# A change to a kernel

A Trainium2 kernel in Tile. Each change is traced through the code before it is run; then its result is given, and at the end why.

## The inputs

From the reference program:

~~~python
D_MODEL = 1024
BATCH = 1
SEQ = 1024
DEPTH = 1
DEC_BATCH = 1
DEC_SEQ = 2048
PAST_LEN = 128
D_MIX = 2 * D_MODEL
D_FOURIER = D_MIX // 4
N_FGROUPS = 8
F_GROUP = D_FOURIER // N_FGROUPS
D_SSM = D_MIX - D_FOURIER
HEAD_DIM = 64
N_HEADS = D_SSM // HEAD_DIM
N_BC_GROUPS = 4
HEADS_PER_GROUP = N_HEADS // N_BC_GROUPS
D_STATE = 128
D_CONV = 5
CONV_PAD = D_CONV // 2
CONV_DIM = D_SSM + 2 * N_BC_GROUPS * D_STATE
CHUNK = 128
D_PLE = 256
D_IN_PROJ = 2 * D_FOURIER + D_SSM + CONV_DIM + 2 * N_HEADS
EPS = 1e-6
kernel_name = 'hybrid_fnet_ssd_bidir_encoder'
_drawn_inputs = setup_inputs
def setup_inputs(seed: int = 0) -> dict:
    key = jax.random.key(seed)
    ks = jax.random.split(key, 20)
    nrm = jax.random.normal
    return {
        'x_prompt': nrm(ks[0], (BATCH, SEQ, D_MODEL), jnp.float32),
        'x_sample': nrm(ks[1], (DEC_BATCH, DEC_SEQ, D_MODEL), jnp.float32),
        'p_prompt': nrm(ks[2], (DEPTH, BATCH, SEQ, D_PLE), jnp.float32),
        'p_sample': nrm(ks[3], (DEPTH, DEC_BATCH, DEC_SEQ, D_PLE), jnp.float32),
        'norm_w': 1.0 + 0.02 * nrm(ks[4], (DEPTH, D_MODEL), jnp.float32),
        'w_in': nrm(ks[5], (DEPTH, D_MODEL, D_IN_PROJ), jnp.float32) * D_MODEL ** -0.5,
        'w_fmix': nrm(ks[6], (DEPTH, N_FGROUPS, F_GROUP, F_GROUP), jnp.float32) * F_GROUP ** -0.5,
        'conv_w': nrm(ks[7], (DEPTH, D_CONV, CONV_DIM), jnp.float32) * D_CONV ** -0.5,
        'conv_b': 0.02 * nrm(ks[8], (DEPTH, CONV_DIM), jnp.float32),
        'a_log_f': jnp.log(jax.random.uniform(ks[9], (DEPTH, N_HEADS), jnp.float32, 1.0, 16.0)),
        'a_log_b': jnp.log(jax.random.uniform(ks[10], (DEPTH, N_HEADS), jnp.float32, 1.0, 16.0)),
        'dt_bias_f': _dt_bias(ks[11]),
        'dt_bias_b': _dt_bias(ks[12]),
        'd_skip': 1.0 + 0.1 * nrm(ks[13], (DEPTH, N_HEADS), jnp.float32),
        'ssd_norm_w': 1.0 + 0.02 * nrm(ks[14], (DEPTH, D_SSM), jnp.float32),
        'w_out': nrm(ks[15], (DEPTH, D_MIX, D_MODEL), jnp.float32) * D_MIX ** -0.5,
        'w_ple_in': nrm(ks[16], (DEPTH, D_PLE, D_MODEL), jnp.float32) * D_PLE ** -0.5,
        'w_ple_gate': nrm(ks[17], (DEPTH, D_MODEL, D_MODEL), jnp.float32) * D_MODEL ** -0.5,
        'final_norm_w': 1.0 + 0.02 * nrm(ks[18], (D_MODEL,), jnp.float32),
    }
def setup_inputs(seed=0):
    import zlib
    import numpy as np
    out = dict(_drawn_inputs(seed))
    spreads = {}
    factors = {'norm_w': 3.143,
     'conv_b': 9.105,
     'ssd_norm_w': 16.015,
     'final_norm_w': 8.399,
     'd_skip': 8.0}
    for name, (base, spread) in spreads.items():
        noise = np.random.default_rng([zlib.crc32(name.encode()), seed]).standard_normal(out[name].shape)
        drawn = base * np.exp(spread * noise) if base else spread * noise
        out[name] = __import__('jax').numpy.asarray(drawn.astype(out[name].dtype))
    for name, factor in factors.items():
        out[name] = (out[name] * factor).astype(out[name].dtype)
    return out
~~~

## The kernel

This version passes the check below. Parts that the changes do not touch are left out, as marked.

~~~python
import math
from contextlib import ExitStack
import concourse.bass as bass
import concourse.tile as tile
from concourse import mybir
from concourse.masks import make_identity
from concourse._compat import with_exitstack
F32 = mybir.dt.float32
F32R = mybir.dt.float32r
BF16 = mybir.dt.bfloat16
AF = mybir.ActivationFunctionType
ALU = mybir.AluOpType
AX = mybir.AxisListType
PSUM = bass.MemoryType.PSUM
DRAM = bass.MemoryType.DRAM
P = 128
DM = 1024
KT = DM // P
TB = 1024
NCH = TB // P
NU = 12
NG = 4
NF = 4
C_ZF, C_UF, C_ZS, C_X = 0, 512, 1024, 2560
C_B, C_C, C_DT = C_X + 1536, C_X + 2048, C_X + 2560
EPS = 1e-6
NEG = -1.0e30
BLOCKS = [
# ... lines 29 to 32 left out
SB = 342
TS = 114
def fourier_place(f):
    return 8 * (f // 2) + 4 * (f % 2)
def unit_place(u):
    g, j = divmod(u, 3)
    return 8 * (g // 2) + 4 * (g % 2) + 1 + j
@with_exitstack
def tile_hybrid_encoder(ctx: ExitStack, tc: tile.TileContext, a):
    nc = tc.nc
    V, S, G, T = nc.vector, nc.scalar, nc.gpsimd, nc.tensor
    const = ctx.enter_context(tc.tile_pool(name="const", bufs=1))
    dram = ctx.enter_context(tc.tile_pool(name="dram", bufs=1, space=DRAM))
    def col(t):
        return t.unsqueeze(len(t.shape))
    Yd = [dram.tile([P, 16, TB], F32, name=f"Yd{i}") for i in range(3)]
    UFd = [dram.tile([P, NF, n], F32, name=f"UFd{i}") for i, n in enumerate((1024, 2048))]
    ZFd = [dram.tile([P, NF, n], F32, name=f"ZFd{i}") for i, n in enumerate((1024, 2048))]
    ROWd = [dram.tile([NCH, 64, P], F32, name=f"ROWd{i}") for i in range(3)]
    EXPd = [dram.tile([NCH, 64, P], F32, name=f"EXPd{i}") for i in range(3)]
    ZSd = dram.tile([P, NU, TB], F32, name="ZSd")
    CTd = dram.tile([P, NG, TB], F32, name="CTd")
    HFd = dram.tile([P, NU, P], F32, name="HFd")
    HBd = dram.tile([P, NU, P], F32, name="HBd")
    WSd = [dram.tile([P, 7, 4, 512], F32, name=f"WSd{i}") for i in range(3)]
    PLd = dram.tile([P, 2, DM], F32, name="PLd")
    Hd = [dram.tile([P, DM], F32, name=f"Hd{i}") for i in range(24)]
    ident = const.tile([P, P], F32, name="ident")
    make_identity(nc, ident)
    ones = const.tile([P, P], F32, name="ones")
    V.memset(ones, 1.0)
    ones_r = const.tile([P, P], F32R, name="ones_r")
    S.copy(ones_r, ones)
    snw = const.tile([P, NU], F32, name="snw")
    eps = const.tile([P, 1], F32, name="eps")
    V.memset(eps, EPS)
    eps4 = const.tile([P, 1], F32, name="eps4")
    V.memset(eps4, 4.0 * EPS)
    def bcast_rows(src, n):
        return src.partition_broadcast(n)
    with ExitStack() as ph:
        up = ph.enter_context(tc.tile_pool(name="up", bufs=1))
        wp = ph.enter_context(tc.tile_pool(name="wp", bufs=2))
        t4 = ph.enter_context(tc.tile_pool(name="t4", bufs=6))
        cp = ph.enter_context(tc.tile_pool(name="cp", bufs=1))
        gp = ph.enter_context(tc.tile_pool(name="gp", bufs=2))
        sp = ph.enter_context(tc.tile_pool(name="sp", bufs=2))
        dp = ph.enter_context(tc.tile_pool(name="dp", bufs=1))
        pp = ph.enter_context(tc.tile_pool(name="pp", bufs=3, space=PSUM))
        bg = ph.enter_context(tc.tile_pool(name="bg", bufs=5, space=PSUM))
        def bank(shape, name):
            return bg.tile(shape, F32, tag="bg", name=name)
        rstd = {}
        def load_x(b, i, eng=nc.sync):
            n = min(TS, b["w"] - i * TS)
            xt = t4.tile([P, DM], F32, tag="t4", name="xt")
            r0 = b["l0"] + i * TS
            eng.dma_start(xt[:n, :], a["x"][b["seq"]][r0:r0 + n, :])
            return xt, n
        nwb = cp.tile([P, DM], F32, name="nwb")
        tri = cp.tile([P, 2, P], F32, name="tri")
        cvr = sp.tile([120, P], F32, tag="y0", name="cvr")
        cvt = cp.tile([P, 120], F32, name="cvt")
        snr = sp.tile([NU, P], F32, tag="y0", name="snr")
        d24 = sp.tile([P, 24], F32, tag="y1", bufs=1, name="d24")
        dsk = cp.tile([P, NU], F32, name="dsk")
        dtb = cp.tile([P, 1], F32, name="dtb")
        elt = cp.tile([P, NCH, NU], F32, name="elt")
        arep = cp.tile([P, 64], F32, name="arep")
        def small_constants():
            nc.sync.dma_start(tri, a["tri"].rearrange("k p c -> p k c"))
            nc.sync.dma_start(cvr[0:100, :], a["conv_w"][0].rearrange("k (t p) -> (k t) p", p=P))
            nc.sync.dma_start(cvr[100:120, :], a["conv_b"][0].rearrange("(t p) -> t p", p=P))
            pcv = bank([P, 120], "pcv")
            T.transpose(out=pcv, in_=cvr, identity=ident[:120, :120])
            V.tensor_scalar(cvt, pcv, 0.5, None, op0=ALU.mult)
            nc.sync.dma_start(snr, a["ssd_norm_w"][0].rearrange("(t p) -> t p", p=P))
            psn = bank([P, NU], "psn")
            T.transpose(out=psn, in_=snr, identity=ident[:NU, :NU])
            V.tensor_copy(snw, psn)
            nc.sync.dma_start(d24, bcast_rows(a["d_skip"][0], P))
            V.tensor_copy(dsk[0:64, :], d24[0:64, 0:24:2])
            V.tensor_copy(dsk[64:128, :], d24[64:128, 1:24:2])
            V.memset(dtb, 0.0)
            nc.sync.dma_start(dtb[0:24, :], col(a["dt_bias_f"][0]))
            nc.sync.dma_start(dtb[32:56, :], col(a["dt_bias_b"][0]))
            V.memset(arep, 0.0)
            nc.sync.dma_start(arep[:, 0:24], bcast_rows(a["a_log_f"][0], P))
            nc.sync.dma_start(arep[:, 32:56], bcast_rows(a["a_log_b"][0], P))
        w_in = a["w_in"][0]
        wdt = cp.tile([P, KT, 2, 64], F32R, name="wdt")
        def dt_weights_in():
            wdr = t4.tile([P, KT, 64], F32, tag="t4", name="wdr")
            V.memset(wdr, 0.0)
            for d in range(2):
                nc.sync.dma_start(
                    wdr[:, :, 32 * d:32 * d + 24],
                    w_in[:, C_DT + 24 * d:C_DT + 24 * (d + 1)].rearrange("(k p) c -> p k c", p=P))
            return wdr
        def dt_weights(wdr):
            S.copy(wdt[:, :, 0, :], wdr)
            V.tensor_tensor(wdt[:, :, 1, :], wdr, wdt[:, :, 0, :].bitcast(F32), op=ALU.subtract)
        def weights_in(c0):
            raw = wp.tile([P, KT, P], F32, tag="wr", bufs=1, name="wr")
            nc.sync.dma_start(raw, w_in[:, c0:c0 + P].rearrange("(k p) c -> p k c", p=P))
            return raw
        def weights_split(raw):
            wh = wp.tile([P, KT, P], F32R, tag="wh", name="wh")
            wl = wp.tile([P, KT, P], F32R, tag="wl", name="wl")
            S.copy(wh, raw)
            G.tensor_tensor(wl, raw, wh.bitcast(F32), op=ALU.subtract)
            return wh, wl
        def weight_sums(i, s0):
# ... lines 146 to 149 left out
            def load():
                t["wb"] = wb = t4.tile([P, 2, 2, 256], F32, tag="t4", name="wb")
                for r in range(2):
                    row = 4 * r + k if m == 2 else 2 * m + r if k == 0 else NF + us[r]
                    nc.sync.dma_start(wb[:, r], w[row * P:(row + 1) * P, :].rearrange(
                        "p (c x) -> p c x", c=2)[:, :, q * 256:q * 256 + 256])
            def scale():
                for r in range(2):
                    if us[r] is not None:
                        S.mul(t["wb"][:, r], t["wb"][:, r], snw[:, us[r]:us[r] + 1])
            def sums(first):
                wb = t["wb"]
                if first:
                    t["ws"] = ws = t4.tile([P, 4, 256], F32, tag="t4", name="ws")
                    G.tensor_tensor(ws[:, 1], wb[:, 0, 1], wb[:, 0, 0], op=ALU.subtract)
                    G.tensor_tensor(ws[:, 0], wb[:, 1, 1], ws[:, 1], op=ALU.subtract)
                else:
                    ws = t["ws"]
                    G.tensor_tensor(ws[:, 2], wb[:, 1, 1], wb[:, 0, 1], op=ALU.subtract)
                    G.tensor_tensor(ws[:, 3], wb[:, 1, 0], ws[:, 0], op=ALU.subtract)
            def store():
                wb, ws = t["wb"], t["ws"]
                qs = slice(q * 256, q * 256 + 256)
                nc.sync.dma_start(WSd[m][:, 0:2, k, qs], wb[:, :, 0, :])
                nc.sync.dma_start(WSd[m][:, 6, k, qs], wb[:, 1, 1, :])
                nc.sync.dma_start(WSd[m][:, 2:6, k, qs], ws)
# ... lines 176 to 180 left out
        U = {}
        def x_normed(b, i, xn):
            xt, n = xn
            if b["n"] == "P":
                junk = sp.tile([P, DM], BF16, tag="R0", bufs=3, name="junk")
                ss = sp.tile([P, 1], F32, tag="ss", name="ss")
                S.activation(junk[:n, :], xt[:n, :], AF.Square, accum_out=ss[:n, :])
                S.activation(ss[:n, :], ss[:n, :], AF.Sqrt, bias=eps[:n, :], scale=1.0 / DM)
                V.reciprocal(ss[:n, :], ss[:n, :])
                rs = ss[:n, :]
            else:
                rs = rstd[b["n"]][:n, i:i + 1]
            V.scalar_tensor_tensor(xt[:n, :], xt[:n, :], rs, nwb[:n, :], op0=ALU.mult, op1=ALU.mult)
        def x_turned(b, i, xn):
            xt, n = xn
            si = i // 3
            if i % 3 == 0:
                U[b["n"], si] = (up.tile([P, KT, SB], F32R, tag=f"uh{si}", name=f"uh{si}"),
                                 up.tile([P, KT, SB], F32R, tag=f"ul{si}", name=f"ul{si}"))
            uh, ul = U[b["n"], si]
            o = i % 3 * TS
            for k4 in range(0, KT, 4):
# ... lines 203 to 208 left out
                V.tensor_tensor(ul[:, k4:k4 + 4, o:o + n], pt[:, :, :n], hs.bitcast(F32), op=ALU.subtract)
        def gate(dst, v):
            S.activation(dst, v, AF.Tanh, scale=0.5)
            V.scalar_tensor_tensor(dst, dst, 1.0, v, op0=ALU.add, op1=ALU.mult)
        before, behind_, slot = {}, {}, [0]
        def pre(s_, fn, *args):
            assert s_ >= slot[0], (s_, slot[0])
            before.setdefault(s_, []).append((fn, args))
        def post(s_, fn, *args):
            assert s_ >= slot[0], (s_, slot[0])
            behind_.setdefault(s_, []).append((fn, args))
        def step(piece=None):
            for fn, args in before.pop(slot[0], []):
                fn(*args)
            if piece is not None:
                piece()
            for fn, args in behind_.pop(slot[0], []):
                fn(*args)
            slot[0] += 1
        class Block:
            def __init__(self, bi):
                self.bi, self.b = bi, BLOCKS[bi]
                self.first_f = self.b["n"] in ("P", "S1")
                W = self.b["w"]
                self.sbs = [(i * SB, min(SB, W - i * SB)) for i in range(3)]
            def own(self, c0, n):
                off = self.b["off"]
                lo, hi = max(c0, off), min(c0 + n, off + TB)
                return slice(lo - c0, hi - c0), slice(lo - off, hi - off)
            def entered(self, d, c):
                return c < NCH - 1 if d else c > 0 or not self.first_f
        class Job:
            def __init__(self, B, kind, i):
                self.B, self.kind, self.i = B, kind, i
                self.c0 = {"C": C_C, "B": C_B, "x": C_X, "z": C_ZS, "uf": C_UF, "zf": C_ZF, "dt": None}[kind]
                if self.c0 is not None:
                    self.c0 += i * P
                self.dst = None
            def load(self):
                self.raw = weights_in(self.c0)
            def split(self):
                self.w = weights_split(self.raw)
            def begin(self):
                b, k = self.B.b, self.kind
                if k in "CBx":
                    raw = self.dst = t4.tile([P, TB + 4], F32, tag="t4", name="raw")
# ... lines 255 to 258 left out
                elif k == "z":
                    self.dst = gp.tile([P, TB], F32, tag="zT", name="zT")
                elif k == "dt":
                    self.dst = gp.tile([P, TB], F32, tag="xT", name="dv")
                else:
                    self.dst = t4.tile([P, TB], F32, tag="t4", name="ft")
            def piece(self, si):
# ... lines 266 to 270 left out
                ps = pp.tile([P, 512], F32, tag="proj", name="ps")
# ... lines 272 to 287 left out
                if k in "CBx":
                    q = B.b["pad"] + c0
                    S.copy(self.dst[:, q:q + n], ps[:, :n])
                elif k == "dt":
                    S.activation(self.dst[:, d_], ps[:, s_], AF.Identity, bias=dtb)
                elif k == "uf":
                    S.copy(self.dst[:, d_], ps[:, s_])
                else:
                    gate(self.dst[:, d_], ps[:, s_])
                if si == 2:
                    self.end()
            def end(self):
                B, k, i, s_ = self.B, self.kind, self.i, slot[0]
                if k == "C":
                    B.CT[i] = CT = gp.tile([P, TB], F32, tag="CT", name="CT")
                    conv(16 + i, self.dst, CT, s_ + (2 if i else 4))
                    if B.b["n"] == "S1":
                        pre(s_ + 9, nc.sync.dma_start, CTd[:, i, :], CT)
                elif k == "B":
                    B.BT[i] = BT = t4.tile([P, TB], F32, tag="t4", name="BT")
                    conv(12 + i, self.dst, BT, s_ + (2 if i else 5))
                elif k == "x":
                    B.units[i].xT = xT = gp.tile([P, TB], F32, tag="xT", name="xT")
                    conv(i, self.dst, xT, s_ + 2)
                elif k == "z":
                    B.units[i].zT = self.dst
                elif k in ("uf", "zf"):
                    t0 = B.b["t0"]
                    pre(s_ + 2, nc.sync.dma_start, (UFd if k == "uf" else ZFd)[B.b["seq"]][:, i, t0:t0 + TB], self.dst)
                else:
                    B.dv = self.dst
        def conv(ct, raw, dst, s_):
            def taps(ks):
                for k in ks:
                    V.scalar_tensor_tensor(dst, raw[:, k:k + TB], cvt[:, 20 * k + ct:20 * k + ct + 1], dst,
                                           op0=ALU.mult, op1=ALU.add)
            def centre():
                S.activation(dst, raw[:, 2:2 + TB], AF.Identity, bias=cvt[:, 100 + ct:101 + ct],
                             scale=cvt[:, 40 + ct:41 + ct])
            def silu():
                S.activation(raw[:, 0:TB], dst, AF.Tanh)
                V.scalar_tensor_tensor(dst, raw[:, 0:TB], 1.0, dst, op0=ALU.add, op1=ALU.mult)
            pre(s_ - 1, centre)
            pre(s_, taps, (0, 1))
            pre(s_ + 1, taps, (3, 4))
            pre(s_ + 2, silu)
        def to_tokens(src, dst, c4, o=None):
            pt = bank([P, 4, P], "ptt")
            for c in range(4):
                T.transpose(out=pt[:, c, :], in_=src[:, (c4 + c) * P:(c4 + c + 1) * P], identity=ident)
            o = c4 if o is None else o
            S.copy(dst[:, o:o + 4, :], pt)
        def dt_turned(B):
            B.pv = sp.tile([P, NCH, 64], F32, tag="xw", name="pv")
            for c4 in range(0, NCH, 4):
                pt = bank([P, 4, P], "ptd")
                for c in range(4):
                    T.transpose(out=pt[:, c, :], in_=B.dv[:, (c4 + c) * P:(c4 + c + 1) * P], identity=ident)
                S.copy(B.pv[:, c4:c4 + 4, :], pt[:, :, 0:64])
                V.tensor_tensor(B.pv[:, c4:c4 + 4, :], pt[:, :, 64:128], B.pv[:, c4:c4 + 4, :], op=ALU.add)
        def dt_softplus(B, part):
            pv = B.pv
            if part:
# ... lines 351 to 356 left out
                B.atm = atm = sp.tile([P, NCH, 64], F32, tag="xw", name="atm")
                V.tensor_tensor(atm, dtm, arep.unsqueeze(1).broadcast_to([P, NCH, 64]), op=ALU.mult)
                return
            dtm = sp.tile([P, NCH, 64], F32, tag="R1", bufs=3, name="dtm")
            dmx = sp.tile([P, NCH, 64], F32, tag="R0", bufs=3, name="dmx")
            de = sp.tile([P, NCH, 64], F32, tag="R0", bufs=3, name="de")
            dz = sp.tile([P, NCH, 64], F32, tag="R1", bufs=3, name="dz")
# ... lines 364 to 374 left out
        def dt_sums(B):
            atm, dtm = B.atm, B.dtm
            B.acs = acs = sp.tile([P, NCH, 64], F32, tag="y0", name="acs")
# ... lines 378 to 385 left out
            B.cd = cd = dp.tile([P, NCH, 64], F32, tag="cd", name="cd")
            S.activation(cd, ptot, AF.Exp)
            B.wd = wd = dp.tile([P, NCH, 64], F32, tag="wd", name="wd")
# ... lines 389 to 391 left out
            B.lb = lb = dp.tile([P, NCH, 64], F32, tag="lb", name="lb")
# ... lines 393 to 395 left out
        def dt_rows(B):
            rows = sp.tile([64, NCH, P], F32, tag="H1", bufs=1, name="rows")
            erow = sp.tile([64, NCH, P], F32, tag="H0", bufs=1, name="erow")
            for c4 in range(0, NCH, 4):
                prw = bank([64, 4, P], "prw")
                for c in range(4):
                    T.transpose(out=prw[:, c, :], in_=B.acs[:, c4 + c, :], identity=ident)
                S.copy(rows[:, c4:c4 + 4, :], prw)
                S.activation(erow[:, c4:c4 + 4, :], prw, AF.Exp)
            B.rows, B.erow = rows, erow
        def dt_out(B):
            nc.sync.dma_start(ROWd[B.bi].rearrange("c h l -> h c l"), B.rows)
            nc.sync.dma_start(EXPd[B.bi].rearrange("c h l -> h c l"), B.erow)
            if B.b["n"] == "S1":
                V.memset(elt, 1.0)
                for c in range(NCH - 2, -1, -1):
                    for h in range(2):
                        e = slice(h * 64, h * 64 + 64)
                        V.tensor_tensor(elt[e, c, :], elt[e, c + 1, :], B.cd[e, c + 1, 32 + h:56:2], op=ALU.mult)
        def group_tokens(B, g, c4):
            if c4 == 0:
                B.Bm[g] = gp.tile([P, NCH, P], F32, tag="Bm", name="Bm")
            to_tokens(B.BT[g], B.Bm[g], c4)
        def group_cb(B, g, c4):
            if c4 == 0:
                B.cb[g] = gp.tile([P, NCH, P], F32, tag="cb", bufs=1, name="cb")
            pc = bank([P, 4, P], "pc")
            for c in range(4):
                sl = slice((c4 + c) * P, (c4 + c + 1) * P)
                T.matmul(pc[:, c, :], lhsT=B.BT[g][:, sl], rhs=B.CT[g][:, sl], start=True, stop=True)
            S.copy(B.cb[g][:, c4:c4 + 4, :], pc)
        class Unit:
            def __init__(self, B, u):
                self.B, self.u, self.g = B, u, u // 3
            def tokens(self, c4):
                self.xm[c4] = xm = gp.tile([P, 4, P], F32, tag="xm", bufs=3, name="xm")
                to_tokens(self.xT, xm, c4, 0)
            def rows_in(self, p):
                B, u, cc = self.B, self.u, 2 * p
                self.R[p] = []
                for d in range(2):
                    hc = 32 * d + 2 * u
                    R = sp.tile([P, 2, 2, P], F32, tag=f"R{d}", bufs=3, name=f"R{d}")
                    nc.sync.dma_start(
                        R.rearrange("p c h l -> p c (h l)"),
                        bcast_rows(ROWd[B.bi][cc:cc + 2, hc:hc + 2, :].rearrange("c h l -> c (h l)"), P))
                    self.R[p].append(R)
            def rows_cut(self, p):
                for d, R in enumerate(self.R[p]):
                    sgn = 1 if d == 0 else -1
                    G.affine_select(
                        out=R.rearrange("p c h l -> p (c h) l"), in_=R.rearrange("p c h l -> p (c h) l"),
                        pattern=[[0, 4], [sgn, P]], compare_op=ALU.is_ge, fill=NEG, base=0,
                        channel_multiplier=-sgn)
            def rows_exp(self, p):
                for d, R in enumerate(self.R[p]):
                    hc = 32 * d + 2 * self.u
                    for c in range(2):
                        for h in range(2):
                            S.activation(R[:, c, h, :], R[:, c, h, :], AF.Exp,
                                         bias=self.B.lb[:, 2 * p + c, hc + h:hc + h + 1])
            def rows_joined(self, p):
                E = self.R[p]
                V.tensor_tensor(E[0], E[0], E[1], op=ALU.add)
                V.tensor_tensor(E[0], E[0],
                                self.B.cb[self.g][:, 2 * p:2 * p + 2, :].unsqueeze(2).broadcast_to([P, 2, 2, P]),
                                op=ALU.mult)
            def diag(self, p):
# ... lines 464 to 471 left out
                if p % 2:
                    self.y[c4] = y = sp.tile([P, 4, P], F32, tag="y0", name="y")
# ... lines 474 to 476 left out
            def weighted(self, d, c4):
                hc = 32 * d + 2 * self.u
                xw = sp.tile([P, 4, 2, 64], F32, tag="xw", name="xw")
                G.tensor_tensor(
                    xw, self.xm[c4].rearrange("p c (h e) -> p c h e", h=2),
                    col(self.B.wd[:, c4:c4 + 4, hc:hc + 2]).broadcast_to([P, 4, 2, 64]), op=ALU.mult)
                self.xw[d, c4] = xw
            def states(self, d, c4):
                B, u, b = self.B, self.u, self.B.b
                if c4 == 4 * d:
                    self.H[d] = sp.tile([P, NCH, P], F32, tag=f"H{d}", bufs=1, name=f"H{d}")
                    if not B.first_f and d == 0:
                        V.tensor_copy(self.H[0][:, 0, :], self.hfirst)
                if (d, c4) == (0, 0):
                    self.hend = sp.tile([P, P], F32, tag="hend", bufs=1, name="hend")
# ... lines 492 to 514 left out
            def state_in(self):
                if not self.B.first_f:
                    self.hfirst = sp.tile([P, P], F32, tag="hfirst", bufs=1, name="hfirst")
                    nc.sync.dma_start(self.hfirst, HFd[:, self.u, :])
            def decays(self, d, c4):
                hc = 32 * d + 2 * self.u
                er = sp.tile([P, 4, P], F32, tag=f"er{d}", bufs=2, name=f"er{d}")
                for h in range(2):
                    nc.sync.dma_start(er[h * 64:h * 64 + 64],
                                      bcast_rows(EXPd[self.B.bi][c4:c4 + 4, hc + h, :], 64))
                self.er[d, c4] = er
            def across(self, c4):
# ... lines 527 to 529 left out
                for d in (1, 0):
# ... lines 531 to 536 left out
                    t = sp.tile([P, 4, P], F32, tag="y1", bufs=1, name="yt")
                    V.tensor_tensor(t[:, cr], po[:, cr], self.er[d, c4][:, cr], op=ALU.mult)
                    V.tensor_tensor(y[:, cr], y[:, cr], t[:, cr], op=ALU.add)
            def gated(self, c4):
                yf = self.y[c4].rearrange("p c l -> p (c l)")
                zT, tk = self.zT, slice(c4 * P, (c4 + 4) * P)
                G.tensor_tensor(yf, yf, zT[:, tk], op=ALU.mult)
                if self.B.b["n"] == "S1":
                    er_b = self.er[1, c4]
                    G.tensor_tensor(er_b, er_b, col(elt[:, c4:c4 + 4, self.u]).broadcast_to([P, 4, P]), op=ALU.mult)
                    G.tensor_tensor(zT[:, tk], er_b.rearrange("p c l -> p (c l)"), zT[:, tk], op=ALU.mult)
            def out(self, c4):
                tk = slice(c4 * P, (c4 + 4) * P)
                nc.sync.dma_start(Yd[self.B.bi][:, unit_place(self.u), tk], self.y[c4].rearrange("p c l -> p (c l)"))
                if self.B.b["n"] == "S1":
                    nc.sync.dma_start(ZSd[:, self.u, tk], self.zT[:, tk])
            def plan(self, s0):
                B, g = self.B, self.g
                self.y, self.xw, self.er, self.H, self.R, self.xm = {}, {}, {}, {}, {}, {}
                if self.u % 3 == 0:
                    for k, s_ in enumerate((1, 3) if g else (4, 5)):
                        post(s0 + s_, group_tokens, B, g, 4 * k)
                    for k, s_ in enumerate((6, 7)):
                        post(s0 + s_, group_cb, B, g, 4 * k)
                for p in range(4):
                    s_ = s0 + 4 + 2 * p
                    pre(s_, self.rows_in, p)
                    pre(s_ + 2, self.rows_cut, p)
                    pre(s_ + 3, self.rows_exp, p)
                    pre(s_ + 4, self.rows_joined, p)
                    post(s_ + 5, self.diag, p)
                post(s0 + 7, self.tokens, 0)
                pre(s0 + 8, self.weighted, 0, 0)
                post(s0 + 8, self.tokens, 4)
                pre(s0 + 6, self.state_in)
                pre(s0 + 9, self.weighted, 1, 4)
                post(s0 + 9, self.states, 0, 0)
                pre(s0 + 10, self.weighted, 0, 4)
                post(s0 + 10, self.states, 1, 4)
                pre(s0 + 11, self.weighted, 1, 0)
                post(s0 + 11, self.states, 0, 4)
                post(s0 + 12, self.states, 1, 0)
                for d in (1, 0):
                    pre(s0 + 11, self.decays, d, 0)
                    pre(s0 + 13, self.decays, d, 4)
                post(s0 + 14, self.across, 0)
                pre(s0 + 16, self.gated, 0)
                pre(s0 + 17, self.out, 0)
                post(s0 + 16, self.across, 4)
                pre(s0 + 18, self.gated, 4)
                pre(s0 + 19, self.out, 4)
        def norm_piece(b, i):
            if i == 0:
                rstd[b["n"]] = dp.tile([P, 9], F32, tag="ss", bufs=1, name="ss")
                V.memset(rstd[b["n"]], 1.0)
            xn = load_x(b, i)
            pre(slot[0] + 2, norm_sum, b, i, xn)
        def norm_sum(b, i, xn):
            xt, n = xn
            ss = rstd[b["n"]]
            S.activation(xt[:n, :], xt[:n, :], AF.Square, accum_out=ss[:n, i:i + 1])
            if i == 8:
                S.activation(ss, ss, AF.Sqrt, bias=eps, scale=1.0 / DM)
                V.reciprocal(ss, ss)
        def ple_weights():
            nc.sync.dma_start(PLd, a["w_ple_in"][0].rearrange("(k p) c -> p k c", p=P))
        rows_ = []
        blocks = [Block(bi) for bi in range(3)]
        for B in blocks:
            J = lambda k, i=0: Job(B, k, i)
            B.CT, B.BT, B.Bm, B.cb = {}, {}, {}, {}
            B.units = [Unit(B, u) for u in range(NU)]
            rows_.append((B, [J("dt"), J("C"), J("B")], "first"))
            rows_.append((B, [J("uf", 0)], None))
            others = {0: J("C", 1), 1: J("B", 1), 2: J("zf", 0), 3: J("C", 2), 4: J("B", 2), 5: J("uf", 1),
                      6: J("C", 3), 7: J("B", 3), 8: J("zf", 1), 9: J("uf", 2), 10: J("zf", 2)}
            for u in range(NU):
                rows_.append((B, [J("x", u)], u))
                rows_.append((B, [J("z", u)], None))
                if u in others:
                    rows_.append((B, [others[u]], None))
            rows_.append((B, [J("uf", 3), J("zf", 3)], "last"))
        n_, coming = 0, []
        for _, js, _ in rows_:
            for k, j in enumerate(js):
                j.last = n_ + 2 * len(js) + k
                if j.c0 is not None:
                    coming.append(j)
            n_ += 3 * len(js)
        coming[0].split_at = coming[1].split_at = -1
        for m in range(2, len(coming)):
            j, k = coming[m], coming[m - 1]
            j.split_at = max(coming[m - 2].last + 1, k.split_at + 2)
            pre(k.split_at + 1, j.load)
            pre(j.split_at, j.split)
        xs = {}
        def x_in(b, i):
            xs[b["n"], i] = load_x(b, i)
        def x_norm(b, i):
            x_normed(b, i, xs[b["n"], i])
        def x_turn(b, i):
            x_turned(b, i, xs.pop((b["n"], i)))
        def decay_rates():
            S.activation(arep, arep, AF.Exp)
            V.tensor_scalar(arep, arep, -1.0, None, op0=ALU.mult)
        with tc.manual_schedule():
            b0 = BLOCKS[0]
            x_in(b0, 0)
            nc.sync.dma_start(nwb, bcast_rows(a["norm_w"][0], P))
            for i in range(1, 3):
                x_in(b0, i)
            wdr = dt_weights_in()
            coming[0].load()
            for i in range(3):
                x_norm(b0, i)
                x_turn(b0, i)
            dt_weights(wdr)
            coming[0].split()
            coming[1].load()
            coming[1].split()
            small_constants()
            for i in range(3, 9):
                pre(max(0, i - 4), x_in, b0, i)
                pre(i - 3, x_norm, b0, i)
                post(i - 3, x_turn, b0, i)
            pre(7, decay_rates)
            for B, js, what in rows_:
                bi, s0 = B.bi, slot[0]
                if what == "first":
                    post(s0 + 7, dt_turned, B)
                    pre(s0 + 8, dt_softplus, B, 0)
                    pre(s0 + 9, dt_softplus, B, 1)
                    post(s0 + 12, dt_sums, B)
                    post(s0 + 14, dt_rows, B)
                    pre(s0 + 16, dt_out, B)
                elif what == "last" and bi < 2:
                    b = BLOCKS[bi + 1]
                    for i, s_ in enumerate((2, 3, 4, 4, 5, 6, 8, 9, 10)):
                        pre(s0 + s_ - (2 if i < 2 else 3), x_in, b, i)
                        pre(s0 + s_, x_norm, b, i)
                        post(s0 + s_, x_turn, b, i)
                elif isinstance(what, int):
                    B.units[what].plan(s0)
# ... lines 680 to 691 left out
    R_ = dict(side="right", reuse_waits="tile")
    L_ = dict(side="left", reuse_waits="tile")
    ox = ctx.enter_context(tc.tile_pool(name="ox", bufs=1, **L_))
    wa = ctx.enter_context(tc.tile_pool(name="wa", bufs=1, **L_))
    NAMES = ("P1", "P2", "P6", "P5", "P7", "P4", "P3")
    def weight_tiles(pool, name):
        return [pool.tile([P, 4, 512], F32R, tag=f"w{x}{name}", name=f"w{x}{name}") for x in "hl"]
    first_w = {}
    def product_weights(m, names, W):
        for name in names:
            pool = wa if name in NAMES[:3] else wb
            wh, wl = first_w.pop(name, None) or weight_tiles(pool, name)
            raw = wl.bitcast(F32)
            ld = nc.sync.dma_start(raw, WSd[m][:, NAMES.index(name)])
            for k in range(4):
                S.copy(wh[:, k, :], raw[:, k, :])
                V.tensor_tensor(wl[:, k, :], raw[:, k, :], wh[:, k, :].bitcast(F32), op=ALU.subtract)
            W[name] = (wh, wl)
        return ld
    def group_rstd(y, sq, sh, pb, rs):
        S.activation(sq, y.rearrange("p (r k) l -> p r k l", r=2)[:, :, 1:4, :], AF.Square)
        for j in (1, 2):
            G.tensor_tensor(sq[:, :, 0, :], sq[:, :, 0, :], sq[:, :, j, :], op=ALU.add)
        S.copy(sh[:, 0], sq[:, :, 0, :])
        G.tensor_tensor(sh[:, 1], sq[:, :, 0, :], sh[:, 0].bitcast(F32), op=ALU.subtract)
        for j in range(2):
            T.matmul(pb, lhsT=ones_r, rhs=sh[:, j], start=(j == 0), stop=(j == 1))
        S.activation(rs, pb, AF.Sqrt, bias=eps4, scale=1.0 / 384.0)
        V.reciprocal(rs, rs)
    def group_scale(y, rs):
        ssd = y.rearrange("p (r k) l -> p r k l", r=2)[:, :, 1:4, :]
        G.tensor_tensor(ssd, ssd, rs.unsqueeze(2).broadcast_to([P, 2, 3, P]), op=ALU.mult)
    with ExitStack() as ph:
        ft_ = ph.enter_context(tc.tile_pool(name="ft_", bufs=1, **R_))
        fp = ph.enter_context(tc.tile_pool(name="fp", bufs=2, **R_))
        fq = ph.enter_context(tc.tile_pool(name="fq", bufs=2, **L_))
        fc = ph.enter_context(tc.tile_pool(name="fc", bufs=1, **L_))
        fpr = ph.enter_context(tc.tile_pool(name="fpr", bufs=1, space=PSUM, **R_))
        fpl = ph.enter_context(tc.tile_pool(name="fpl", bufs=1, space=PSUM, **L_))
        shapes = dict(yv=([2048], 1, F32), Z=([2048], 1, F32), qh=([4, P], 2, F32R), ql=([4, P], 2, F32R),
                      ee=([512], 1, F32), eo=([512], 1, F32), ed=([2], 2, F32))
        def fq_tile(tag):
            shape, bufs, dt = shapes[tag]
            return fq.tile([P] + shape, dt, tag=tag, bufs=bufs, name=tag)
        fq_first = {tag: fq_tile(tag) for tag in shapes}
        def fq_next(tag):
            return fq_first.pop(tag) if tag in fq_first else fq_tile(tag)
        bd = fp.tile([P, 2, P], F32, bufs=1, name="bd")
        nc.sync.dma_start(bd, a["bdft"].rearrange("k p c -> p k c"))
        alt = fp.tile([P, 2], F32, bufs=1, name="alt")
        V.memset(alt[:, 0:1], 1.0)
        V.memset(alt[:, 1:2], -1.0)
        wbd = fp.tile([P, NF, P], F32, bufs=1, name="wbd")
# ... lines 745 to 748 left out
        def load_u(seq, f):
            U = fp.tile([P, 2048], F32, tag="U", name="U")
            n = 1024 * (seq + 1)
            nc.sync.dma_start(U[:, :n], UFd[seq][:, f, :])
            return U
        first_u = [load_u(0, 0)]
        tabs = []
        for i in range(4):
            pool = ft_ if i < 2 else fc
            th = pool.tile([P, 4, 512], F32R, bufs=1, name=f"th{i}")
            tl = pool.tile([P, 4, 512], F32R, bufs=1, name=f"tl{i}")
            tabs.append((th, tl))
        def load_table(i, ks):
            th, tl = tabs[i]
            for k in ks:
                tr_ = fp.tile([P, 512], F32, tag="traw", name="traw")
                ld = nc.sync.dma_start(tr_, a["tabs"][i, k * P:(k + 1) * P, :])
                S.copy(th[:, k, :], tr_)
                V.tensor_tensor(tl[:, k, :], tr_, th[:, k, :].bitcast(F32), op=ALU.subtract)
            return ld
# ... lines 769 to 771 left out
        y_first = ox.tile([P, 2, 8, P], F32, tag="big", name="y_first")
        first_y = [Yd[0][:, 0:8, q * P:q * P + P] for q in range(2)]
        W = {}
        order = [(0, f) for f in range(NF)] + [(1, f) for f in range(NF)]
        for step, (seq, f) in enumerate(order):
# ... lines 777 to 788 left out
            N = 1024 * (seq + 1)
            M, H = N // 2, N // 4
            kt = H // P
            def table(i, part, k):
                if N == 2048:
                    return tabs[i][part][:, k, :]
                return tabs[i % 2][part][:, k, i // 2:512:2]
            scale = 0.5 / math.sqrt(N * 64.0)
            pm = fpr.tile([P, 2, P], F32, tag="pm", name="pm")
            for i in range(2):
                T.matmul(pm[:, i, :], lhsT=bd[:, i, :], rhs=wbd[:, f, :], start=True, stop=True)
            mt = fp.tile([P, 2, P], F32, tag="mt", name="mt")
            S.activation(mt, pm, AF.Copy, scale=scale)
            mats = [mt[:, i, :] for i in range(2)]
            U = first_u.pop(0) if first_u else load_u(seq, f)
            last = step == len(order) - 1
            Z = fq_next("Z")
            nc.sync.dma_start(Z[:, :N], ZFd[seq][:, f, :])
            Ue = fp.tile([P, 1025], F32, tag="Ue", bufs=1, name="Ue")
            Uo = fp.tile([P, 1025], F32, tag="Uo", bufs=1, name="Uo")
# ... lines 809 to 812 left out
            folds = [fp.tile([P, 512], F32, tag=f"fold{i}", name=f"fold{i}") for i in range(4)]
# ... lines 814 to 819 left out
            edge = fp.tile([P, 4], F32, tag="edge", name="edge")
            V.tensor_copy(edge[:, 0:1], Ue[:, H:H + 1])
            junk = fp.tile([P, 514], BF16, tag="junk", bufs=1, name="junk")
# ... lines 823 to 825 left out
            pe = fpr.tile([P, 2], F32, tag="pm", name="pe")
# ... lines 827 to 829 left out
            if last:
                for q in range(2):
                    pb = fpr.tile([P, 2, P], F32, tag="pm", name="pb")
                    sq = fp.tile([P, 2, 3, P], F32, tag="Uo", bufs=1, name="sq")
                    sh = fp.tile([P, 2, 2, P], F32R, tag="traw", name="sh")
                    rs = fp.tile([P, 2, P], F32, tag="fold0", name="rs")
# ... lines 836 to 838 left out
            for i in range(4):
                pq = fpr.tile([P, 4, P], F32, tag="pq", bufs=2, name="pq")
# ... lines 841 to 846 left out
                pr = (fpr if i < 2 else fpl).tile([P, 512], F32, tag="pr", bufs=2 + i // 2, name="pr")
# ... lines 848 to 865 left out
            E_ = G
# ... lines 867 to 871 left out
    wb = ctx.enter_context(tc.tile_pool(name="wb", bufs=1, **L_))
    placed = {x: wb.tile([P, 4, 512], F32R, tag=f"w{x}", name=f"w{x}")
# ... lines 874 to 876 left out
    mp = ctx.enter_context(tc.tile_pool(name="mp", bufs=1, **R_))
    mps = ctx.enter_context(tc.tile_pool(name="mps", bufs=1, space=PSUM, reuse_waits="tile"))
    todo = [(bi, c) for bi in range(3) for c in range(NCH)]
    NP = len(todo) // 2
    def halves(src11, src12, src21, src22):
        A = {}
        def two(name, src):
            ah = mp.tile([P, 4, P], F32R, tag="ah", bufs=7, name="ah")
            al = mp.tile([P, 4, P], F32R, tag="al", bufs=7, name="al")
            S.copy(ah, src)
            V.tensor_tensor(al, src, ah.bitcast(F32), op=ALU.subtract)
            A[name] = (ah, al)
        def diff(x, y, op):
            t = mp.tile([P, 4, P], F32, tag="s32", bufs=3, name="s32")
            V.tensor_tensor(t, x, y, op=op)
            return t
# ... lines 893 to 906 left out
        return A
    def product(ps, A, W, op, name, first=True):
        (ah, al), (wh, wl) = A[op], W[name]
        i = 0
        for k in range(4):
            for at, wt in ((ah, wh), (ah, wl), (al, wh)):
                T.matmul(ps, lhsT=at[:, k, :], rhs=wt[:, k, :], start=(first and i == 0), stop=(i == 11),
                         skip_group_check=not first)
                i += 1
    def bank(tag, **kw):
        return mps.tile([P, 512], F32, tag=tag, name=tag, **kw)
    def kept(ps):
        t = mp.tile([P, 512], F32, tag="pu", bufs=3, name="pu")
        S.copy(t, ps)
        return t
    N0, N1 = slice(0, 512), slice(512, 1024)
    def residual(src):
        ht = mp.tile([P, DM], F32, tag="ht", bufs=4, name="ht")
        nc.sync.dma_start(ht, src)
        return ht
    def turned(i):
        hts, E = [], []
        for bi, c in todo[2 * i:2 * i + 2]:
            hts.append(residual(Hd[bi * NCH + c]))
        def turn(src, nk):
            pt = mps.tile([P, 4, P], F32, tag="sm", bufs=3, name="pt")
            for k in range(nk):
                T.transpose(out=pt[:, k, :], in_=src[:, k * P:(k + 1) * P], identity=ident)
            return pt
        def kept21():
            t = mp.tile([P, 4, P], F32, tag="s32", bufs=3, name="s32")
            S.copy(t, turn(hts[1], 4))
            return t
        A = halves(lambda: turn(hts[0], 4), lambda: turn(hts[0][:, 512:], 4), kept21, lambda: turn(hts[1][:, 512:], 4))
        for bi, c in todo[2 * i:2 * i + 2]:
            b = BLOCKS[bi]
            r0 = b["t0"] + c * P
            pl = q4.tile([P, 256], F32, tag="pl", bufs=2, name="pl")
            nc.sync.dma_start(pl, a["p"][b["seq"]][r0:r0 + P, :])
            pt = turn(pl, 2)
            eh = q4.tile([P, 2, P], F32R, tag="eh", bufs=2, name="eh")
            el = q4.tile([P, 2, P], F32R, tag="el", bufs=2, name="el")
# ... lines 949 to 952 left out
    with ExitStack() as ph:
        yp = ph.enter_context(tc.tile_pool(name="yp", bufs=1, **R_))
        hbs, behind = [], []
        def incoming(p):
            hb = yp.tile([P, 6, P], F32, tag="hb", name="hb")
            nc.sync.dma_start(hb, HBd[:, 6 * p:6 * p + 6, :])
            hbs.append(hb)
        def prepare(p, i):
            ys, hts, rss = [], [], []
            for q in range(2):
# ... lines 963 to 967 left out
                else:
                    y = yp.tile([P, 8, P], F32, tag="y", bufs=4, name="y")
                    nc.sync.dma_start(y, Yd[bi][:, 8 * p:8 * p + 8, tk])
                ys.append(y)
                if b["n"] == "S1":
                    if not behind:
                        behind.append(ox.tile([P, 2, 8, P], F32, tag="big", name="big"))
# ... lines 975 to 977 left out
                    for g in range(2):
                        po = mps.tile([P, 3, P], F32, tag="sm", bufs=3, name="po")
# ... lines 980 to 982 left out
            for q in range(2):
# ... lines 984 to 988 left out
                sq = yp.tile([P, 2, 3, P], F32, tag="sq", bufs=1, name="sq")
                sh = yp.tile([P, 2, 2, P], F32R, tag="sh", bufs=2, name="sh")
                pb = mps.tile([P, 2, P], F32, tag="sm", bufs=3, name="pb")
                rs = yp.tile([P, 2, P], F32, tag="rs", bufs=3, name="rs")
                group_rstd(ys[q], sq, sh, pb, rs)
                rss.append(rs)
            def rest():
                for q in range(2):
                    if rss:
                        group_scale(ys[q], rss[q])
                    bi, c = todo[2 * i + q]
                    b = BLOCKS[bi]
                    r0 = b["t0"] + c * P
                    hts.append(residual(Hd[bi * NCH + c] if p else a["x"][b["seq"]][r0:r0 + P, :]))
                quarter = lambda q, r: (lambda: ys[q][:, 4 * r:4 * r + 4, :])
                return halves(quarter(0, 0), quarter(0, 1), quarter(1, 0), quarter(1, 1)), hts
            return rest
        def outputs(i, W, A, hts):
            def add(q, ns, ps):
                h = hts[q][:, ns]
                V.tensor_tensor(h, ps, h, op=ALU.add)
                return lambda t: G.tensor_tensor(h, h, t, op=ALU.add)
# ... lines 1011 to 1036 left out
        for n, (p, i) in enumerate(steps):
            cur, after = ready, coming
            with tc.issue_after(ld.ins):
# ... lines 1040 to 1045 left out
                else:
                    ph.close()
                    q4 = ctx.enter_context(tc.tile_pool(name="q4", bufs=1, **R_))
                    ready = turned(0)
            outputs(i, W, *cur)
            if i == NP - 1:
                W = {}
                last_w = product_weights(p + 1, NAMES, W)
    wph = ox.tile([P, 2, DM], F32R, tag="big", name="wph")
    wpl = q4.tile([P, 2, DM], F32R, name="wpl")
# ... lines 1056 to 1060 left out
    fn = q4.tile([P, DM], F32, name="fn")
    with tc.issue_after(last_w.ins):
        nc.sync.dma_start(fn, bcast_rows(a["final_norm_w"], P))
    for i in range(NP):
        (A, hts, E), ready = ready, turned(i + 1) if i + 1 < NP else None
        X, Y, Z = bank("X"), bank("Y"), bank("Z")
        ss = q4.tile([P, 2, 2], F32, tag="ss", bufs=2, name="ss")
        def finish(c, n, src, add=None):
            ns = (N0, N1)[n]
            sg = q4.tile([P, 512], F32, tag="sg", bufs=3, name="sg")
# ... lines 1071 to 1084 left out
            junk = q4.tile([P, 512], F32, tag="sg", bufs=3, name="junk")
            S.activation(junk, hts[c][:, ns], AF.Square, accum_out=ss[:, n, c:c + 1])
        def norm(cs):
            sc = slice(cs[0], cs[-1] + 1)
            rs = q4.tile([P, 2], F32, tag="rs", bufs=2, name="rs")
# ... lines 1090 to 1139 left out
_INS = ["x_prompt", "x_sample", "p_prompt", "p_sample", "norm_w", "w_in", "w_fmix", "conv_w", "conv_b", "a_log_f",
        "a_log_b", "dt_bias_f", "dt_bias_b", "d_skip", "ssd_norm_w", "w_out", "w_ple_in", "w_ple_gate", "final_norm_w"]
_OUTS = [(1, 1024, 1024), (1, 2048, 1024)]
def kernel(**inputs):
# ... lines 1144 to 1151 left out
    for n, v in host.items():
        arrays[f"in_{n}"] = v
        aps[n] = nc.dram_tensor(f"in_{n}", v.shape, F32, kind="ExternalInput").ap()
    outs = [nc.dram_tensor(f"out_{i}", s, F32, kind="ExternalOutput").ap() for i, s in enumerate(_OUTS)]
# ... lines 1156 to 1164 left out
~~~

## The check

Each version is built for the chip and then run in the instruction-level simulator with its race detector on. The run must end, and the outputs must be finite and agree with the reference within bounds. A version can fail by a data race, a semaphore race, a deadlock, NaN or inf, wrong values, a read of memory that it has not written, or a refusal by the build. The simulator fills memory that was never written with NaN and refuses most reads of bytes that still belong to an earlier tile. Tile gives a tile its slot at its first write; tiles of one tag take their slots in the order in which the code first writes them, while other ready work may be reordered; a deadlock over slots is found when the kernel is built.

## Change 1, to the kernel above

~~~diff
--- before.py
+++ after.py
@@ -99,30 +99,31 @@
         dtb = cp.tile([P, 1], F32, name="dtb")
         elt = cp.tile([P, NCH, NU], F32, name="elt")
         arep = cp.tile([P, 64], F32, name="arep")
-        def small_constants():
-            nc.sync.dma_start(tri, a["tri"].rearrange("k p c -> p k c"))
+        def small_in():
             nc.sync.dma_start(cvr[0:100, :], a["conv_w"][0].rearrange("k (t p) -> (k t) p", p=P))
             nc.sync.dma_start(cvr[100:120, :], a["conv_b"][0].rearrange("(t p) -> t p", p=P))
+            V.memset(dtb, 0.0)
+            V.memset(arep, 0.0)
+            nc.sync.dma_start(dtb[0:24, :], col(a["dt_bias_f"][0]))
+            nc.sync.dma_start(dtb[32:56, :], col(a["dt_bias_b"][0]))
+            nc.sync.dma_start(tri, a["tri"].rearrange("k p c -> p k c"))
+            nc.sync.dma_start(snr, a["ssd_norm_w"][0].rearrange("(t p) -> t p", p=P))
+            nc.sync.dma_start(d24, bcast_rows(a["d_skip"][0], P))
+            nc.sync.dma_start(arep[:, 0:24], bcast_rows(a["a_log_f"][0], P))
+            nc.sync.dma_start(arep[:, 32:56], bcast_rows(a["a_log_b"][0], P))
+        def small_constants():
             pcv = bank([P, 120], "pcv")
             T.transpose(out=pcv, in_=cvr, identity=ident[:120, :120])
             V.tensor_scalar(cvt, pcv, 0.5, None, op0=ALU.mult)
-            nc.sync.dma_start(snr, a["ssd_norm_w"][0].rearrange("(t p) -> t p", p=P))
             psn = bank([P, NU], "psn")
             T.transpose(out=psn, in_=snr, identity=ident[:NU, :NU])
             V.tensor_copy(snw, psn)
-            nc.sync.dma_start(d24, bcast_rows(a["d_skip"][0], P))
             V.tensor_copy(dsk[0:64, :], d24[0:64, 0:24:2])
             V.tensor_copy(dsk[64:128, :], d24[64:128, 1:24:2])
-            V.memset(dtb, 0.0)
-            nc.sync.dma_start(dtb[0:24, :], col(a["dt_bias_f"][0]))
-            nc.sync.dma_start(dtb[32:56, :], col(a["dt_bias_b"][0]))
-            V.memset(arep, 0.0)
-            nc.sync.dma_start(arep[:, 0:24], bcast_rows(a["a_log_f"][0], P))
-            nc.sync.dma_start(arep[:, 32:56], bcast_rows(a["a_log_b"][0], P))
         w_in = a["w_in"][0]
         wdt = cp.tile([P, KT, 2, 64], F32R, name="wdt")
         def dt_weights_in():
-            wdr = t4.tile([P, KT, 64], F32, tag="t4", name="wdr")
+            wdr = sp.tile([P, KT, 64], F32, tag="R1", bufs=3, name="wdr")
             V.memset(wdr, 0.0)
             for d in range(2):
                 nc.sync.dma_start(
@@ -305,7 +306,7 @@
                         pre(s_ + 9, nc.sync.dma_start, CTd[:, i, :], CT)
                 elif k == "B":
                     B.BT[i] = BT = t4.tile([P, TB], F32, tag="t4", name="BT")
-                    conv(12 + i, self.dst, BT, s_ + (2 if i else 5))
+                    conv(12 + i, self.dst, BT, s_ + (2 if i else 3))
                 elif k == "x":
                     B.units[i].xT = xT = gp.tile([P, TB], F32, tag="xT", name="xT")
                     conv(i, self.dst, xT, s_ + 2)
@@ -602,14 +603,19 @@
             nc.sync.dma_start(PLd, a["w_ple_in"][0].rearrange("(k p) c -> p k c", p=P))
         rows_ = []
         blocks = [Block(bi) for bi in range(3)]
-        for B in blocks:
+        for bi, B in enumerate(blocks):
             J = lambda k, i=0: Job(B, k, i)
             B.CT, B.BT, B.Bm, B.cb = {}, {}, {}, {}
             B.units = [Unit(B, u) for u in range(NU)]
-            rows_.append((B, [J("dt"), J("C"), J("B")], "first"))
+            rows_.append((B, [J("dt"), J("C"), J("B")] if bi else [J("C"), J("B"), J("dt")], "first"))
             rows_.append((B, [J("uf", 0)], None))
+            if not bi:
+                rows_.append((B, [J("zf", 0)], None))
             others = {0: J("C", 1), 1: J("B", 1), 2: J("zf", 0), 3: J("C", 2), 4: J("B", 2), 5: J("uf", 1),
                       6: J("C", 3), 7: J("B", 3), 8: J("zf", 1), 9: J("uf", 2), 10: J("zf", 2)}
+            if not bi:
+                others.update({2: J("uf", 1), 5: J("zf", 1), 8: J("uf", 2), 9: J("zf", 2)})
+                del others[10]
             for u in range(NU):
                 rows_.append((B, [J("x", u)], u))
                 rows_.append((B, [J("z", u)], None))
@@ -643,37 +649,48 @@
             b0 = BLOCKS[0]
             x_in(b0, 0)
             nc.sync.dma_start(nwb, bcast_rows(a["norm_w"][0], P))
-            for i in range(1, 3):
-                x_in(b0, i)
-            wdr = dt_weights_in()
+            x_in(b0, 1)
+            x_in(b0, 2)
             coming[0].load()
-            for i in range(3):
-                x_norm(b0, i)
-                x_turn(b0, i)
-            dt_weights(wdr)
+            x_in(b0, 3)
+            x_in(b0, 4)
+            x_norm(b0, 0)
+            x_norm(b0, 1)
+            x_turn(b0, 0)
+            x_norm(b0, 2)
+            x_turn(b0, 1)
             coming[0].split()
             coming[1].load()
+            x_in(b0, 5)
+            wdr = dt_weights_in()
+            x_norm(b0, 3)
+            x_turn(b0, 2)
             coming[1].split()
-            small_constants()
+            pre(0, small_in)
+            pre(2, dt_weights, wdr)
+            post(2, small_constants)
             for i in range(3, 9):
-                pre(max(0, i - 4), x_in, b0, i)
-                pre(i - 3, x_norm, b0, i)
+                if i > 3:
+                    pre(i - 4, x_norm, b0, i)
+                if i > 5:
+                    pre(i - 6, x_in, b0, i)
                 post(i - 3, x_turn, b0, i)
-            pre(7, decay_rates)
+            pre(9, decay_rates)
             for B, js, what in rows_:
                 bi, s0 = B.bi, slot[0]
                 if what == "first":
-                    post(s0 + 7, dt_turned, B)
-                    pre(s0 + 8, dt_softplus, B, 0)
-                    pre(s0 + 9, dt_softplus, B, 1)
-                    post(s0 + 12, dt_sums, B)
-                    post(s0 + 14, dt_rows, B)
-                    pre(s0 + 16, dt_out, B)
+                    q = s0 if bi else s0 + 2
+                    post(q + 7, dt_turned, B)
+                    pre(q + 8, dt_softplus, B, 0)
+                    pre(q + 9, dt_softplus, B, 1)
+                    post(q + 13, dt_sums, B)
+                    post(q + 14, dt_rows, B)
+                    pre(q + 16, dt_out, B)
                 elif what == "last" and bi < 2:
                     b = BLOCKS[bi + 1]
                     for i, s_ in enumerate((2, 3, 4, 4, 5, 6, 8, 9, 10)):
-                        pre(s0 + s_ - (2 if i < 2 else 3), x_in, b, i)
-                        pre(s0 + s_, x_norm, b, i)
+                        pre(s0 + max(0, s_ - 4), x_in, b, i)
+                        pre(s0 + s_ - 1, x_norm, b, i)
                         post(s0 + s_, x_turn, b, i)
                 elif isinstance(what, int):
                     B.units[what].plan(s0)
~~~

### Trace

1. Hunks in order.
 - `small_constants` is split: `small_in` holds the DMAs and memsets of cvr, snr (tag y0), d24 (y1), dtb, arep, tri.
 - `wdr` moves from tag t4 to tag R1 (2 KiB, bufs 3).
 - The B conv for i=0 goes from `s_ + 5` to `s_ + 3`.
 - Block 0's first row becomes C, B, dt. `zf 0` gets its own row, `others` is remapped and `others[10]` deleted.
 - The prelude has new x_in/x_norm/x_turn slots, `dt_weights` at pre 2, `small_constants` at post 2, decay_rates at pre 9.
 - The dt chain shifts by two for block 0, and dt_sums runs at +13.
 - The x loads for the next block move to `max(0, s_ - 4)`, the norms to `s_ - 1`.

2. Do the small constants exist before use? `small_in` is pre 0. The dt piece's `bias=dtb` is first read in slot 2. `cvt` is written at post 2. C ends in slot 6, B in slot 7, so both `centre` calls fall at pre 9. `arep` is exponentiated at pre 9 and read by softplus part 1 at pre 11. Each memset precedes the DMA into the same tile in code order. The unseen weight_sums calls (lines 680 to 691) read snw; their slots are not shown. The visible readers are served.

3. `wdr`: 8*64*4 = 2048 bytes, equal to an R1 tile. It is written in the prelude and read last in `dt_weights` at pre 2, before the dt piece of slot 2. The next R1 tiles come with dt_softplus at pre 10. Closed.

4. Input tiles of block 0, tag t4, six slots. x0 to x4 are loaded, and x5 after turns 0 and 1. x6 and raw C come in slot 0, x7 and raw B in slot 1 (x3 is turned at post 0), x8 at pre 2 (x4 is turned at post 1). The second projection section starts in slot 3, after turn 5 at post 2; the third in slot 6, after turn 8 at post 5. Each norm precedes its turn. This fits.

5. Weights: coming[0] and [1] are C and B with last = 6, 7. `uf 0` loads at pre 0 and splits at 7; `zf 0` loads at pre 8 and splits at 9; `x 0` loads at pre 10 and splits at 12. Two wh/wl slots suffice, because each split follows the last use two jobs back.

6. dt chain, block 0: dt ends in slot 8, is turned at post 9, softplus runs at 10 and 11, sums at 15, rows at 16, out at pre 18. Unit 0 starts at slot 15, so `rows_in` is at pre 19. Later blocks: sums at post 13, rows at post 14, out at pre 16, registered before unit 0's rows_in of the same slot. The order holds.

7. Unit spacing in block 0. Units 0 to 9 are followed by an extra job, so they stand 9 slots apart. With `del others[10]`, unit 11 starts only 6 slots after unit 10. Let s be unit 10's start.
 R0 has 3 slots. At pre s+10 unit 10's p=1, 2 and 3 occupy them (p=1 feeds diag at post s+11), and unit 11's p=0 asks for a fourth. The writer is an SP DMA, so this alone may be only a stall on that queue.
 H0 has bufs=1. Unit 11's `states(0, 0)` is at post s+15, while unit 10's `across(4)` is at post s+16. The H lines of `across` are left out, so this remains a strong suspicion.

8. Does the passing code already write a tile ahead of its slot's release? At its block boundary, with L the start of the last row, x0 is loaded at L+0; uf3's `ft` is written in slot L; x1, x2, x3 at pre L+1; zf3's `ft` in slot L+1: six t4 tiles. x4 follows at pre L+2, before x0 is turned at post L+2. So an SP DMA waiting for a later release of another engine is tolerated there, while the compute writers ft find slots free. Step 7's R0 excess is thus not a failure by itself.

9. The same boundary after the change. `max(0, s_ - 4)` for (2, 3, 4, 4, 5, ...) gives 0, 0, 0, 0, 1, 2, 4, 5, 6.
 - pre L: x0, x1, x2, x3 take four t4 slots. Unit 11's raw is freed by `silu` at pre L (x ends at L-4, conv base L-2, silu two later), registered earlier.
 - slot L: uf3's ft takes the fifth.
 - pre L+1: x4 takes the sixth.
 - slot L+1: zf3's ft, tag t4, needs a seventh.
 The first release is x0 by `x_turn` at post L+2; uf3's ft lives past its third piece. First writes keep code order within the tag, so x4 keeps the sixth slot. The seventh writer is `gate(...)`: a ScalarE activation, then a VectorE op. `tc.manual_schedule()` fixes the order of both queues, so everything behind them stops.

10. Can TensorE reach x_turn 0 while ScalarE and VectorE stand still? At block 0's end, L = s+12. The slots of `pp` are ps of L (drained), L+1 (held) and L+2 (free slot): fine. The `bg` tag has 5 banks.
 - post L+1: `tokens(0)` of unit 11 holds one bank, because its S.copy is behind the gate. Diag of unit 10's p=2 also falls here and seems to keep one through p=3 (lines left out).
 - post L+2 = s+14: `across(0)` of unit 10 makes po tiles for d = 1 and 0, drained by VectorE: two banks.
 - Also post L+2: `tokens(4)` of unit 11, another bank held by ScalarE.
 That is five. `x_turned` runs last in the list, since "last" registers after the unit plans, and loops over two k4 groups needing banks. They need ScalarE or VectorE, which wait for the t4 slot that only finishing x0's turn frees. The ring closes: ScalarE gate, t4 slot, TensorE transposes of x0, bg bank, ScalarE copy.

11. Could another t4 release break the ring? x1 to x4 are turned later still, and uf3's store waits for slot L+6. Any weight_sums tile would add pressure. Nothing visible releases one.

12. Weighing: steps 2 to 6 close. Step 9's seventh t4 tile on a compute queue, with the bank count of step 10 and the H0 suspicion of step 7, points to a slot deadlock that the build should report. The unseen lines of diag, across and x_turned leave some doubt about the exact bank count. No race or stale read is expected, since Tile adds the waits. Forecast: the build finds a deadlock over slots near the boundary of block 0 and block 1.

Verdict before the run: it deadlocks (chance of passing: 20 in 100).

### Result

The version deadlocked.

~~~text
DeadlockException: Deadlock detected!
Tile R0_6699 (needed by I-6700, InstDMACopy from kernel.py::440) is waiting for a slot of tag 'R0' (without tag= or offset=, a tile's tag is its name) of pool 'sp' (bufs=3); all of that tag's slots are held by R0_6440, R0_6446, R0_6571.
Tile pt_6758 (needed by I-6759, InstMatmult from kernel.py::206) is waiting for a slot of tag 'bg' of pool 'bg' (bufs=5); all of that tag's slots are held by pd_6677, po0_6742, po1_6734, ptt_6683, ptt_6750.
Tile ft_6649 (needed by I-6675, InstActivation from kernel.py::212) is waiting for a slot of tag 't4' of pool 't4' (bufs=6); all of that tag's slots are held by ft_6585, xt_6577, xt_6579, xt_6581, xt_6583, xt_6647.
If the tiles on a line above must be live at the same time, raise bufs= for their tag or give some of them another tag.
  line 1177, in kernel: with _tile.TileContext(nc, schedule_with_timeline_sim=True) as tc:
~~~

## Trying a fix

Step 9 found it: `ft_6649` is zf3's seventh t4 tile behind `ft_6585` and five `xt`; step 10 supplies `pt_6758`'s full bg tag. `R0_6699` belongs to step 7's six-slot spacing; its H0 suspicion likely deadlocks next. Repair: later x loads, and unit 11 nine slots behind unit 10.

~~~diff
--- before.py
+++ after.py
@@ -690,9 +690,9 @@
                     b = BLOCKS[bi + 1]
                     for i, s_ in enumerate((2, 3, 4, 4, 5, 6, 8, 9, 10)):
-                        pre(s0 + max(0, s_ - 4), x_in, b, i)
+                        pre(s0 + s_ - (2 if i < 2 else 3), x_in, b, i)
                         pre(s0 + s_ - 1, x_norm, b, i)
                         post(s0 + s_, x_turn, b, i)
                 elif isinstance(what, int):
-                    B.units[what].plan(s0)
+                    B.units[what].plan(s0 + (3 if (bi, what) == (0, 11) else 0))
                     if 2 <= what < 10:
                         weight_sums(8 * bi + what - 2, s0)
~~~

x0 to x3 and both `ft` tiles fill six t4 slots; x4 asks at L+2, as in the passing kernel. Unit spacing is nine again, so R0 and H0 follow the tested pattern. Unit 11 now ends at L+16: its last xT read is post L+5, before dt's tile at L+6, and the block 1 dt sums come at L+19. Left-out bank use and norm or weight-sum slots at the shorter boundary remain the risk. Chance of passing: 72 in 100.

The patched version passed the check.

The run confirms that the patched build orders; the version was not run on a chip. The patch cures the fault. It gives up the earlier loads of x1 to x8, though the earlier norms stay, and runs unit 11's plan three slots later, so that it reaches past block 1's first row. Neither hunk was tested alone, so the need for the second is unproven. "its H0 suspicion likely deadlocks next" rests partly on left-out lines. "its last xT read is post L+5" holds only for the printed lines: the lines that use `dsk` are left out and may read `xT` later. The tag `xT` has two slots, so the `dt` tile can take the slot of unit 10's `xT` even so.

## Why change 1 failed

The rule comes from the message, that when all of a tag's slots are held one must be released before the next tile of that tag is written, and from `tc.manual_schedule()` around this code, under which each engine issues its instructions in the order in which the kernel wrote them. A compute write in excess therefore holds everything behind it on its engine in such a region.

Before the change, x4 was loaded at pre L+2, after `zf` 3's `ft` had its slot, and `others[10]` kept units 10 and 11 nine slots apart.

On a chip. The build stops while the instructions are being ordered, so no program exists and nothing reaches a chip.

The trace in hindsight. The forecast of a deadlock was right. Step 9 decided it, and step 10 supplied the bank ring. The result supports the count in step 10, which rested on left-out lines of `diag` and `across`. The `R0` excess of step 7 does appear, as a waiting DMA; it is likely unit 11's third pair, at pre s+14. Step 7's `H0` suspicion was never run alone. The patched version does not have it, since unit 11's `states(0, 0)` now falls at post s+18, after unit 10's `across(4)` at post s+16.

To carry over. When loads are moved earlier or a job is dropped from a slot schedule, recount at the block boundary the live tiles of each shared tag. If the tile in excess is written by an in-order compute queue, check whether its release needs anything that waits behind that write in the same queue, such as the draining of PSUM banks here.
